# A change to a kernel

A Trainium2 kernel in raw Bass. Each change is traced through the code before it is run; then its result is given, and at the end why.

## The inputs

From the reference program:

~~~python
D_MODEL = 1024
BATCH = 1
SEQ = 1024
DEPTH = 2
HEAD_DIM = 128
HEADS_PER_GROUP = 4
ATT_PATTERNS = ((128, 1), (512, 4), (2048, 16))
N_GROUPS = 3
N_ATT_HEADS = N_GROUPS * HEADS_PER_GROUP
ATT_QKV_WIDTH = N_ATT_HEADS * HEAD_DIM
ATT_OUT_WIDTH = HEADS_PER_GROUP * HEAD_DIM
ATT_BLOCK = 64
NEG_INF = -1e30
LRU_WIDTH = D_MODEL
LRU_BLOCKS = 4
LRU_BLOCK_WIDTH = LRU_WIDTH // LRU_BLOCKS
CONV_WIDTH = 4
CONV_LEFT = 2
RG_C = 8.0
NORM_EPS = 1e-6
IN_WIDTH = 3 * ATT_QKV_WIDTH + ATT_OUT_WIDTH + 2 * LRU_WIDTH + 2 * D_MODEL
kernel_name = "hybrid_dilated_attn_rglru_encoder"
_drawn_inputs = setup_inputs
def setup_inputs(seed: int = 0) -> dict:
    key = jax.random.key(seed)
    ks = jax.random.split(key, 16)
    f32 = jnp.float32
    nrm = lambda k, shp, scale: jax.random.normal(k, shp, f32) * scale
    a_init = jax.random.uniform(ks[11], (DEPTH, 2, LRU_WIDTH), f32, 0.9, 0.999)
    p0 = a_init ** (1.0 / RG_C)
    return {
        "x": nrm(ks[0], (BATCH, SEQ, D_MODEL), 1.0),
        "norm_g": 1.0 + nrm(ks[1], (DEPTH, D_MODEL), 0.1),
        "w_in": nrm(ks[2], (DEPTH, D_MODEL, IN_WIDTH), D_MODEL ** -0.5),
        "b_gate": nrm(ks[3], (DEPTH, 2 * D_MODEL), 0.1),
        "conv_w": nrm(ks[4], (DEPTH, CONV_WIDTH, LRU_WIDTH), CONV_WIDTH ** -0.5),
        "conv_b": nrm(ks[5], (DEPTH, LRU_WIDTH), 0.05),
        "rg_w_a": nrm(ks[6], (DEPTH, 2, LRU_BLOCKS, LRU_BLOCK_WIDTH, LRU_BLOCK_WIDTH), LRU_BLOCK_WIDTH ** -0.5),
        "rg_b_a": nrm(ks[7], (DEPTH, 2, LRU_WIDTH), 0.1),
        "rg_w_x": nrm(ks[8], (DEPTH, 2, LRU_BLOCKS, LRU_BLOCK_WIDTH, LRU_BLOCK_WIDTH), LRU_BLOCK_WIDTH ** -0.5),
        "rg_b_x": nrm(ks[9], (DEPTH, 2, LRU_WIDTH), 0.1),
        "rg_lam": jnp.log(p0) - jnp.log1p(-p0),
        "w_o_att": nrm(ks[12], (DEPTH, ATT_OUT_WIDTH, D_MODEL), ATT_OUT_WIDTH ** -0.5),
        "w_o_lru": nrm(ks[13], (DEPTH, LRU_WIDTH, D_MODEL), LRU_WIDTH ** -0.5),
        "w_out": nrm(ks[14], (DEPTH, D_MODEL, D_MODEL), D_MODEL ** -0.5),
        "final_g": 1.0 + nrm(ks[15], (D_MODEL,), 0.1),
    }
def setup_inputs(seed=0):
    import zlib
    import numpy as np
    out = dict(_drawn_inputs(seed))
    spreads = {}
    factors = {'rg_b_a': 5.793, 'rg_b_x': 3.164}
    for name, (base, spread) in spreads.items():
        noise = np.random.default_rng([zlib.crc32(name.encode()), seed]).standard_normal(out[name].shape)
        drawn = base * np.exp(spread * noise) if base else spread * noise
        out[name] = __import__('jax').numpy.asarray(drawn.astype(out[name].dtype))
    for name, factor in factors.items():
        out[name] = (out[name] * factor).astype(out[name].dtype)
    return out
~~~

## The kernel

This version passes the check below. Parts that the changes do not touch are left out, as marked.

~~~python
from contextlib import ExitStack
import numpy as np
import concourse.bass as bass
from concourse import mybir
ALU = mybir.AluOpType
ACT = mybir.ActivationFunctionType
F32 = mybir.dt.float32
F32R = mybir.dt.float32r
P = 128
D_MODEL, SEQ, DEPTH = 1024, 1024, 2
KT = D_MODEL // P
HALF = 512
# ... lines 13 to 25 left out
PHASES = (("PRE", 1), ("LRU", 3), ("LRUL", 1), ("LMIX", 2), ("LMIXL", 1), ("QK", 1), ("ATT", 3), ("ATTL", 1),
          ("AMIX", 3), ("AMIXL", 1), ("WOUT", 3), ("WOUTL", 1))
def phases(**n):
    return {name: n.get(name, 0) for name, _ in PHASES}
JOBS = phases(PRE=2, LRU=6, LRUL=8, LMIX=4, LMIXL=4, QK=2, ATT=10, ATTL=10, AMIX=4, AMIXL=2, WOUT=2, WOUTL=2)
N_JOBS = sum(JOBS[name] * times for name, times in PHASES)
class Count:
    def __init__(self, sem, per, head=0, by=1):
        self.sem, self.per, self.head, self.by = sem, per, head, by
# ... lines 35 to 39 left out
    def after(self, l, phase, i, k):
        return (l * self.layer + i * self.per[phase] + (self.start[phase] + k)) * self.by + self.head
# ... lines 42 to 78 left out
        jobs += [("w_o_lru", m * P) for m in outs] + [gate(1, m) for m in gates]
    jobs += [qkv(0, 0, 0), qkv(1, 0, 0)]
    for h in range(HEADS_PER_GROUP):
        jobs += [qkv(2, 0, h)] + [qkv(w, g, h) for g in (1, 2) for w in range(3)] + [("w_in", 3 * QKV + h * HEAD_DIM)]
        jobs += [qkv(0, 0, h + 1), qkv(1, 0, h + 1)] if h + 1 < HEADS_PER_GROUP else [gate(0, 0), gate(0, 1)]
    for i in range(KT // 2):
        jobs += [("w_o_att", (2 * i + t) * P) for t in range(2)]
        jobs += [gate(0, 2 * i + 2), gate(0, 2 * i + 3)] if 2 * i + 2 < KT else []
    return jobs + [("w_out", m * P) for m in range(KT)]
def build(nc, xT, blocks, params, norm_table, bias_table, identity, outT):
    with ExitStack() as ctx:
        names = [0]
        def sem(name):
            names[0] += 1
            return ctx.enter_context(nc.semaphore(name))
        def count(name, head=0, by=1, **per):
            return Count(sem(name), phases(**per), head, by)
        def counts(name, head=0, by=1, **per):
            return Count(sem(name), per, head, by)
        half_jobs = {name: n // 2 for name, n in JOBS.items()}
        dense = dict(JOBS, LRU=4, LRUL=6)
        raw_in = [counts(f"raw_in{p}", by=16, **half_jobs) for p in range(2)]
        w_hi = counts("w_hi", **JOBS)
        w_lo = counts("w_lo", head=2, **JOBS)
        job_done = counts("job_done", **dense)
        rg_done = count("rg_done", LRU=8, LRUL=8)
        norm_done = count("norm_done", PRE=2)
        x_used = count("x_used", PRE=KT - 1)
        pair_free = [
            count("pair_free0", head=1, PRE=1, LRU=4, LRUL=5, LMIX=2, LMIXL=2, QK=1, ATT=5, ATTL=5, AMIX=2, AMIXL=1,
                  WOUT=1, WOUTL=1),
            count("pair_free1", head=1, PRE=1, LRU=4, LRUL=5, LMIX=2, LMIXL=2, QK=1, ATT=6, ATTL=6, AMIX=2, AMIXL=1,
                  WOUT=1, WOUTL=1),
            count("pair_free2", head=1, PRE=1, LRU=2, LRUL=2),
            count("pair_free3", head=1, PRE=1, LRU=2, LRUL=2, ATT=2, ATTL=2),
        ]
        bank_free = [count(f"bank_free{n}", head=1, ATT=BANK_USES // 2, ATTL=BANK_USES // 2) for n in range(2)]
        x_in = [sem(f"x_in{n}") for n in range(KT)]
        sq_ready = count("sq_ready", head=KT, WOUT=2, WOUTL=2)
        sumsq_step = count("sumsq_step", head=KT + 1, WOUT=2, WOUTL=2, AMIXL=1)
        xg_hi = count("xg_hi", head=KT, WOUT=2, WOUTL=2)
        xg_lo = count("xg_lo", head=KT, WOUT=2, WOUTL=2)
        norm_step = count("norm_step", PRE=2)
        xf_ready = count("xf_ready", PRE=KT)
        xh_ready = count("xh_ready", PRE=KT)
# ... lines 124 to 130 stand in the diff
        x_scaled = count("x_scaled", PRE=1)
        conv_step = count("conv_step", PRE=6, LRU=4)
        xc_hi = count("xc_hi", PRE=2, LRU=2)
        xc_lo = count("xc_lo", PRE=2, LRU=2)
        silu_tanh = count("silu_tanh", LRU=2, LRUL=2, ATT=1, ATTL=1)
        decay_ready = count("decay_ready", LRU=4, LRUL=4)
        half_decay = count("half_decay", LRU=4, LRUL=4)
        root_ready = count("root_ready", LRU=4, LRUL=4)
        rec_step = count("rec_step", LRU=20, LRUL=20)
        y_hi = count("y_hi", LRU=2, LRUL=2)
        y_lo = count("y_lo", head=1, LRU=2, LRUL=2)
        unit_ready = count("unit_ready", ATT=BANK_USES, ATTL=BANK_USES)
        qkv_ready = count("qkv_ready", QK=2, ATT=9, ATTL=7)
        bias_in = count("bias_in", head=16, by=16, ATT=1, ATTL=1)
        max_out = count("max_out", by=16, ATT=8, ATTL=8)
        max_in = count("max_in", by=16, ATT=1, ATTL=1)
        max_step = count("max_step", ATT=3, ATTL=3)
        negmax_out = count("negmax_out", by=16, ATT=1, ATTL=1)
        negmax_in = [count(f"negmax_in{g}", by=16, ATT=(3, 3, 2)[g], ATTL=(3, 3, 2)[g]) for g in range(N_GROUPS)]
        exp_done = count("exp_done", ATT=N_UNITS, ATTL=N_UNITS)
        den_out = count("den_out", by=16, ATT=8, ATTL=8)
        den_in = count("den_in", by=16, ATT=1, ATTL=1)
        den_step = count("den_step", ATT=3, ATTL=3)
        rden_out = count("rden_out", by=16, ATT=1, ATTL=1)
        rden_in = count("rden_in", by=16, ATT=1, ATTL=1)
        pv_done = count("pv_done", ATT=3, ATTL=3)
        asm_step = count("asm_step", head=1, ATT=3, ATTL=3)
        asm_start = count("asm_start", ATT=1, ATTL=1)
        ya_hi = count("ya_hi", ATT=1, ATTL=1)
        ya_lo = count("ya_lo", ATT=1, ATTL=1)
        mix_done = count("mix_done", AMIX=2, AMIXL=2)
        mh_ready = count("mh_ready", AMIXL=KT)
        ml_dve = count("ml_dve", AMIXL=len(ML_DVE))
        ml_pool = count("ml_pool", AMIXL=len(ML_POOL))
        xold_in = [count(f"xold_in{p}", by=16, WOUT=1, WOUTL=1) for p in range(2)]
        const_in = sem("const_in")
        started = sem("started")
        out_done = sem("out_done")
        KB = 1024
        base = (nc.sbuf_base + 63) // 64 * 64
        at = [base]
        def place(name, shape, dtype=F32, offset=None):
            size = int(np.prod(shape[1:])) * 4
            if offset is None:
                offset = at[0]
# ... lines 176 to 187 left out
        stream = place("stream", [P, KT, SEQ], offset=m_at)
# ... lines 189 to 224 left out
        par_all = place("par_all", [P, DEPTH, N_PAR])
# ... lines 226 to 229 left out
        norm_g = place("norm_g", [P, (DEPTH + 1) * KT])
# ... lines 231 to 240 left out
        kept = nc.dram_tensor("kept", [KT, P, SEQ], F32, kind="Internal").ap()
        max_d = nc.dram_tensor("max_d", [N_GROUPS, SEQ], F32, kind="Internal").ap()
        den_d = nc.dram_tensor("den_d", [N_GROUPS, SEQ], F32, kind="Internal").ap()
        negmax_d = nc.dram_tensor("negmax_d", [SEQ], F32, kind="Internal").ap()
        rden_d = nc.dram_tensor("rden_d", [1, SEQ], F32, kind="Internal").ap()
        def hold(engine, semaphore, value):
            if not isinstance(value, int):
                value = engine.to_reg(value)
            engine.wait_ge(started, 1)
            engine.wait_ge(semaphore, value)
        def one(i):
            return slice(i, i + 1) if isinstance(i, int) else bass.ds(i, 1)
        def col(table, i):
            return table[:, one(i)]
        def tile_of(tensor, i):
            return tensor[:, i, :] if isinstance(i, int) else tensor[:, bass.ds(i, 1), :].rearrange("p a s -> p (a s)")
        def stat_pieces(table, row, g):
            if g == 0:
                return [(table[:, 0:7], row[64:960].rearrange("(c p) -> p c", p=P)),
                        (table[0:64, 7:8], row[960:1024].rearrange("(p c) -> p c", c=1)),
                        (table[64:128, 7:8], row[0:64].rearrange("(p c) -> p c", c=1))]
            if g == 1:
                return [(table[:, 8:12], row[256:768].rearrange("(p r) -> p r", r=4)),
                        (table[0:64, 12:16], row[768:1024].rearrange("(p r) -> p r", r=4)),
                        (table[64:128, 12:16], row[0:256].rearrange("(p r) -> p r", r=4))]
            by_token = row.rearrange("(n b j) -> b n j", b=2, j=KT)
            return [(table[0:64, 16:24], by_token[0]), (table[64:128, 16:24], by_token[1])]
        def by_group(g, ap):
            if g == 0:
                return ap
            if g == 1:
                return ap.rearrange("p (n r) -> p r n", r=4)
            return ap.rearrange("p (n b j) -> p j b n", b=2, j=8)
        def in_group(g, ap):
            if g == 0:
                return ap
            if g == 1:
                return ap.rearrange("p (r n) -> p r n", r=4)
            return ap.rearrange("p (j b n) -> p j b n", b=2, j=8)
        block = ctx.enter_context(nc.Block())
        @block.sync
        def _(sp):
            for table, source in ((norm_g, norm_table), (ident, identity)):
                sp.dma_start(table[:], source).then_inc(const_in, 16)
            def load(l, phase, i, k, width=KT * P):
                start = JOBS_START[phase]
                j = l * N_JOBS + i * JOBS[phase] + (start + k)
# ... lines 288 to 307 stand in the diff
                    hold(sp, b.sem, b.after(l, phase, h, use // 2 + 1))
                for sbuf, dram in stat_pieces(rowmax, max_d[g], g):
                    sp.dma_start(dram, sbuf, allow_slow_non_contiguous=True).then_inc(max_out.sem, 16)
            def exchange_max(l, phase, h, next_bias):
                send_max(l, phase, h, 2)
                sp.dma_start(bias[:], next_bias).then_inc(bias_in.sem, 16)
                hold(sp, max_out.sem, max_out.after(l, phase, h, 8))
                sp.dma_start(stat_c[:], max_d.rearrange("g (p i) -> p g i", i=KT)).then_inc(max_in.sem, 16)
                hold(sp, max_step.sem, max_step.after(l, phase, h, 3))
                sp.dma_start(negmax_d.rearrange("(p i) -> p i", i=KT), stat_t[:, 2, :]).then_inc(negmax_out.sem, 16)
                hold(sp, negmax_out.sem, negmax_out.after(l, phase, h, 1))
                for g in range(N_GROUPS):
                    for sbuf, dram in stat_pieces(negmax, negmax_d, g):
                        sp.dma_start(sbuf, dram, allow_slow_non_contiguous=True).then_inc(negmax_in[g].sem, 16)
            def exchange_den(l, phase, h):
                for g in range(N_GROUPS):
                    hold(sp, exp_done.sem, exp_done.after(l, phase, h, UNITS_OF[g].stop))
                    for sbuf, dram in stat_pieces(den, den_d[g], g):
                        sp.dma_start(dram, sbuf, allow_slow_non_contiguous=True).then_inc(den_out.sem, 16)
                hold(sp, den_out.sem, den_out.after(l, phase, h, 8))
                sp.dma_start(stat_c[:], den_d.rearrange("g (p i) -> p g i", i=KT)).then_inc(den_in.sem, 16)
                hold(sp, den_step.sem, den_step.after(l, phase, h, 3))
                sp.dma_start(rden_d[0].rearrange("(p i) -> p i", i=KT), stat_t[:, 2, :]).then_inc(rden_out.sem, 16)
                hold(sp, rden_out.sem, rden_out.after(l, phase, h, 1))
                hold(sp, asm_step.sem, asm_step.after(l, phase, h, 0))
                sp.dma_start(rden[:], rden_d.broadcast_to([P, SEQ])).then_inc(rden_in.sem, 16)
            def loads(l, phase, i, ks, width=KT * P):
                for k in ks:
                    load(l, phase, i, k, width)
            def slot_loads(l, phase, h):
                loads(l, phase, h, range(2, 4))
                send_max(l, phase, h, 0)
                loads(l, phase, h, range(4, 7))
                send_max(l, phase, h, 1)
                loads(l, phase, h, range(7, 10))
            loads(0, "PRE", 0, range(1))
# ... lines 344 to 354 stand in the diff
                loads(l, "QK", 0, range(2))
                loads(l, "ATT", 0, range(2))
                slot_loads(l, "ATT", 0)
                with sp.Fori(0, 2) as h:
                    loads(l, "ATT", h + 1, range(1))
                    exchange_max(l, "ATT", h, bias_table[bass.ds(h + 1, 1)].rearrange("a p c -> (a p) c"))
                    loads(l, "ATT", h + 1, range(1, 2))
                    exchange_den(l, "ATT", h)
                    slot_loads(l, "ATT", h + 1)
                loads(l, "ATTL", 0, range(1))
                exchange_max(l, "ATT", 2, bias_table[3])
                loads(l, "ATTL", 0, range(1, 2))
                exchange_den(l, "ATT", 2)
                slot_loads(l, "ATTL", 0)
                loads(l, "AMIX", 0, range(1), ATT_OUT)
                exchange_max(l, "ATTL", 0, bias_table[0])
                loads(l, "AMIX", 0, range(1, 2), ATT_OUT)
                exchange_den(l, "ATTL", 0)
                loads(l, "AMIX", 0, range(2, 4))
                with sp.Fori(1, 3) as i:
# ... lines 375 to 389 stand in the diff
            def split_hi(l, phase, i, k, width=KT * P):
                r = raw_in[k % 2]
                act.wait_ge(r.sem, r.after(l, phase, i, k // 2 + 1))
                act.activation(wh[:, k % 2, 0:width], raw[:, k % 2, 0:width], ACT.Copy).then_inc(w_hi.sem, 1)
            def job(l, phase, i, k):
                act.wait_ge(job_done.sem, job_done.after(l, phase, i, k))
            def root_mean_square(l):
                act.wait_ge(norm_done.sem, norm_done.after(l, "PRE", 0, 1))
                act.activation(rms[:], pair[2][:, 0:KT], ACT.Sqrt, bias=eps[:], scale=1.0 / D_MODEL)\
                    .then_inc(pair_free[2].sem, 1)
            def take_x(l, t):
                job(l, "PRE", 0, t + 1)
                act.activation(xs[:, t, :], pair[t][:], ACT.Copy).then_inc(pair_free[t].sem, 1)
            def xn_hi(l, k):
                if k < KT - 1:
                    act.wait_ge(x_used.sem, x_used.after(l, "PRE", 0, k + 1))
                else:
                    job(l, "PRE", 0, 2)
                act.wait_ge(xf_ready.sem, xf_ready.after(l, "PRE", 0, k + 1))
                act.activation(xh[:, k, :], xf[:, k % 4, :], ACT.Copy).then_inc(xh_ready.sem, 1)
            def start_conv(l, phase, i, b, t):
                c = b * TPB + t
                act.activation(xc[:, t, :], xs[:, t, :] if phase == "PRE" else pair[t][:], ACT.Identity, scale=col(par, c + (PAR_CONV + 2 * KT)),
                               bias=col(par, c + PAR_CONV_B)).then_inc(conv_init.sem, 1)
            def split_xc(l, phase, i, b, t, frees):
                if phase == "PRE":
                    act.wait_ge(conv_step.sem, conv_step.after(l, phase, i, 3 * t + 3))
                else:
                    act.wait_ge(pair_free[t].sem, pair_free[t].after(l, phase, i, frees))
                act.activation(tile_of(yh, b * TPB + t), xc[:, t, :], ACT.Copy).then_inc(xc_hi.sem, 1)
            def square(tile, p, step, n):
                act.activation(sq[:, p, :], tile, ACT.Square).then_inc(sq_ready.sem, 1)
            def rec_tanh(l, phase, i, b, o):
                d, t, which = o // 4, o // 2 % 2, o % 2
                q = (2 + o) % 4
                to = ((root0, gated0), (root1, gated1))[d][which]
                act.wait_ge(rg_done.sem, rg_done.after(l, phase, i, o + 1))
                bias_at = b * TPB + ((HALF_RGA, HALF_RGX)[which] + d * KT + t)
                act.activation(to[:, t, :], pair[q][:], ACT.Tanh, scale=0.5, bias=col(half, bias_at))\
                    .then_inc(pair_free[q].sem, 1)
            def rec_decay(l, phase, i, b, d):
                root = (root0, root1)[d]
                for t in range(2):
                    q = (2 + d * 4 + t * 2) % 4
                    act.wait_ge(pair_free[q].sem, pair_free[q].after(l, phase, i, RG_FREES[d * 4 + t * 2]))
# ... lines 435 to 451 left out
            def merge_gate(l, branch, m, p):
                act.activation(tile_of(stream, m) if branch else gate[:, p, :], pair[p][:], ACT.Tanh, scale=0.5,
                               bias=col(half, m + (HALF_GATT, HALF_GLRU)[branch])).then_inc(pair_free[p].sem, 1)
            def lru(l, phase, i, b, last):
# ... lines 456 to 490 left out
                for t in range(2):
                    act.wait_ge(rec_step.sem, rec_step.after(l, phase, i, 18 + 2 * t))
                    act.activation(tile_of(yh, b * TPB + t), hsum[:, t, :], ACT.Copy).then_inc(y_hi.sem, 1)
# ... lines 494 to 536 left out
            def assemble(l, phase, h):
# ... lines 538 to 542 left out
                act.activation(tile_of(yah, slot), acc[:], ACT.Copy, scale=0.5).then_inc(ya_hi.sem, 1)
# ... lines 544 to 564 left out
                    merge_gate(l, 0, 1, 1)
                    split_hi(l, "AMIX", 0, 1, ATT_OUT)
                else:
                    qkv(l, phase, h, 8, "q", 0, qT, 0)
                    split_next(l, phase, h, 0)
                    qkv(l, phase, h, 9, "k", 0, kT, 1)
                    split_next(l, phase, h, 1)
                    assemble(l, phase, h)
            def split_merged(l, m):
                act.wait_ge(mix_done.sem, mix_done.after(l, "AMIX", 0, m + 1))
                act.activation(mh[:, m, :], stream[:, m, :], ACT.Copy).then_inc(mh_ready.sem, 1)
            def gain_hi(tile, n, gain):
                act.activation(tile_of(xh, n), tile, ACT.Copy, scale=col(norm_g, gain)).then_inc(xg_hi.sem, 1)
            def take_new(l, phase, i, p, n):
                act.wait_ge(sumsq_step.sem, sumsq_step.after(l, phase, i, p - 1))
                act.wait_ge(pair_free[p].sem, pair_free[p].after(l, phase, i, 1))
                gain_hi(tile_of(stream, n), n, l * KT + (KT + n))
                square(tile_of(stream, n), p, sq_ready, n)
            for n in range(KT):
                act.dma_start(stream[:, n, :], xT[n]).then_inc(x_in[n], 16)
            act.wait_ge(const_in, 48)
            for n in range(KT):
                if n == 2 or n == 5:
                    split_hi(0, "PRE", 0, n // 4)
                act.wait_ge(x_in[n], 16)
                gain_hi(stream[:, n, :], n, n)
                if n >= 2:
                    act.wait_ge(sumsq_step.sem, n)
                square(stream[:, n, :], n % 2, sq_ready, n)
            with act.Fori(0, DEPTH) as l:
                act.wait_ge(par_step.sem, par_step.after(l, "PRE", 0, 3))
                act.activation(lam_t[:, 1, :], lam_t[:, 0, :], ACT.Exp, scale=-1.0).then_inc(lam_exp.sem, 1)
                take_x(l, 0)
                split_hi(l, "LRU", 0, 0)
                root_mean_square(l)
                act.wait_ge(par_step.sem, par_step.after(l, "PRE", 0, 20))
                for k in range(KT):
                    xn_hi(l, k)
                    if k == 1:
                        act.wait_ge(x_scaled.sem, x_scaled.after(l, "PRE", 0, 1))
                        start_conv(l, "PRE", 0, 0, 0)
                    if k == 3:
                        take_x(l, 1)
                        split_hi(l, "LRU", 0, 1)
                act.wait_ge(pair_free[3].sem, pair_free[3].after(l, "PRE", 0, 1))
# ... lines 610 to 616 stand in the diff
                with act.Fori(0, 2) as i:
                    mix(l, "LMIX", i, 1)
                for k in range(4):
                    job(l, "LMIXL", 0, k + 1)
                    split_hi(l, ("LMIXL", "QK")[k // 2], 0, (k + 2) % 4)
                for p, (which, to) in enumerate((("q", qT), ("k", kT))):
                    qkv(l, "QK", 0, p, which, 0, to, p)
                    split_hi(l, "ATT", 0, p)
                with act.Fori(0, 3) as h:
                    attention(l, "ATT", h, False)
                attention(l, "ATTL", 0, True)
                with act.Fori(0, 3) as i:
                    mix(l, "AMIX", i, 0)
                for p in range(2):
                    for m in range(3 * p, 3 * p + 3):
                        split_merged(l, m)
                    job(l, "AMIXL", 0, p + 1)
                    split_hi(l, "WOUT", 0, p)
                split_merged(l, 6)
                split_merged(l, 7)
                with act.Fori(0, 3) as i:
                    for p in range(2):
                        job(l, "WOUT", i, p + 1)
                        split_next(l, "WOUT", i, p)
                        take_new(l, "WOUT", i, p, i * 2 + p)
                for p in range(2):
                    job(l, "WOUTL", 0, p + 1)
                    split_hi(l + 1, "PRE", 0, p)
                    take_new(l, "WOUTL", 0, p, KT - 2 + p)
            root_mean_square(DEPTH)
        @block.gpsimd
        def _(pool):
            pool.memset(eps[:], EPS).then_inc(w_lo.sem, 1)
            pool.memset(ones[:], 1.0).then_inc(w_lo.sem, 1)
            pool.memset(negmax[:], 0.0).then_inc(started, 1)
            def low(to, full, high, signal):
                pool.tensor_tensor(to, full, high.bitcast(F32), ALU.subtract).then_inc(signal.sem, 1)
            def split_lo(l, phase, i, k, width=KT * P):
                pool.wait_ge(w_hi.sem, w_hi.after(l, phase, i, k + 1))
                low(wl[:, k % 2, 0:width], raw[:, k % 2, 0:width], wh[:, k % 2, 0:width], w_lo)
            def split_next(l, phase, i, k, width=KT * P):
                pool.wait_ge(w_hi.sem, w_hi.after(l, phase, i + 1, k + 1))
                low(wl[:, k % 2, 0:width], raw[:, k % 2, 0:width], wh[:, k % 2, 0:width], w_lo)
            def low_xc(l, phase, i, b, t):
                pool.wait_ge(xc_hi.sem, xc_hi.after(l, phase, i, t + 1))
                low(tile_of(yl, b * TPB + t), xc[:, t, :], tile_of(yh, b * TPB + t), xc_lo)
            def low_y(l, phase, i, b, t):
                pool.wait_ge(y_hi.sem, y_hi.after(l, phase, i, t + 1))
                low(tile_of(yl, b * TPB + t), hsum[:, t, :], tile_of(yh, b * TPB + t), y_lo)
# ... lines 666 to 680 left out
            def clear_sum():
                pool.memset(sumsq[:], 0.0).then_inc(sumsq_step.sem, 1)
            def add_square(p, have, prior):
                pool.wait_ge(sq_ready.sem, have)
                pool.wait_ge(sumsq_step.sem, prior)
                pool.tensor_tensor(sumsq[:], sumsq[:], sq[:, p, :], ALU.add).then_inc(sumsq_step.sem, 1)
# ... lines 687 to 689 left out
            with pool.Fori(0, DEPTH) as l:
                split_lo(l, "LRU", 0, 0)
                for k in range(1, KT, 2):
                    pool.wait_ge(xh_ready.sem, xh_ready.after(l, "PRE", 0, k + 1))
                    low(xl[:, k, :], xf[:, k % 4, :], xh[:, k, :], xl_pool)
                    if k == 3:
                        split_lo(l, "LRU", 0, 1)
                for t in range(2):
                    low_xc(l, "PRE", 0, 0, t)
                with pool.Fori(0, 3) as b:
                    lru(l, "LRU", b, b, False)
                lru(l, "LRUL", 0, 3, True)
                with pool.Fori(0, 2) as i:
# ... lines 703 to 710 left out
                        split_lo(l, phase, 0, k)
                with pool.Fori(0, 3) as h:
                    for k in range(2, 10):
                        split_lo(l, "ATT", h, k)
                    for k in (0, 1):
                        split_next(l, "ATT", h, k)
                for k in range(2, 10):
                    split_lo(l, "ATTL", 0, k)
                for k in (0, 1):
                    split_lo(l, "AMIX", 0, k, ATT_OUT)
                with pool.Fori(0, 3) as i:
                    for k in (2, 3):
                        split_lo(l, "AMIX", i, k)
                    for k in (0, 1):
                        split_next(l, "AMIX", i, k, ATT_OUT)
                split_lo(l, "WOUT", 0, 0)
                hold(pool, job_done.sem, job_done.after(l, "AMIXL", 0, 2))
                for n, m in enumerate(ML_POOL):
                    pool.wait_ge(mh_ready.sem, mh_ready.after(l, "AMIXL", 0, m + 1))
                    low(ml[:, m, :], stream[:, m, :], mh[:, m, :], ml_pool)
                    if n == 0:
                        split_lo(l, "WOUT", 0, 1)
                clear_sum()
                with pool.Fori(0, 3) as i:
                    for p in range(2):
                        split_next(l, "WOUT", i, p)
                        add_square(p, sq_ready.after(l, "WOUT", i, p + 1), sumsq_step.after(l, "WOUT", i, p))
                for p in range(2):
                    add_square(p, sq_ready.after(l, "WOUTL", 0, p + 1), sumsq_step.after(l, "WOUTL", 0, p))
                    split_lo(l + 1, "PRE", 0, p)
        @block.vector
        def _(dve):
            for n, s in enumerate([pair_free[0], pair_free[1], pair_free[2], pair_free[3], bank_free[0], bank_free[1],
                                   y_lo, asm_step]):
                dve.memset(rowmax[:, n:n + 1], 0.0).then_inc(s.sem, 1)
            dve.wait_ge(const_in, 48)
            def gain_lo(tile, n, gain):
                dve.scalar_tensor_tensor(out=tile_of(xl, n), in0=tile, scalar=col(norm_g, gain),
                                         in1=tile_of(xh, n).bitcast(F32), op0=ALU.mult, op1=ALU.subtract)\
                    .then_inc(xg_lo.sem, 1)
            def normalise(l, final=False):
                dve.wait_ge(pair_free[2].sem, pair_free[2].after(l, "PRE", 0, 1))
                dve.reciprocal(rinv[:], rms[:]).then_inc(norm_step.sem, 1)
                dve.wait_ge(norm_step.sem, norm_step.after(l, "PRE", 0, 1))
                dve.tensor_tensor(diag[:], ident[:].unsqueeze(1).broadcast_to([P, KT, P]),
# ... lines 756 to 761 stand in the diff
                                                 op0=ALU.mult, op1=ALU.mult).then_inc(fin_ready, 1)
                    return
                dve.wait_ge(pair_free[0].sem, pair_free[0].after(l, "PRE", 0, 1))
                dve.tensor_tensor(xs[:, 0, :], xs[:, 0, :], pair[3][:], ALU.mult).then_inc(x_scaled.sem, 1)
                for k in range(KT):
                    if k >= 4 and k % 2:
                        dve.wait_ge(xl_pool.sem, xl_pool.after(l, "PRE", 0, k // 2 - 1))
                    elif k >= 4:
                        dve.wait_ge(xl_dve.sem, xl_dve.after(l, "PRE", 0, k // 2 - 1))
                    dve.scalar_tensor_tensor(out=xf[:, k % 4, :], in0=stream[:, k, :], scalar=col(norm_g, l * KT + k),
                                             in1=pair[3][:], op0=ALU.mult, op1=ALU.mult).then_inc(xf_ready.sem, 1)
                    if k % 2:
                        dve.wait_ge(xh_ready.sem, xh_ready.after(l, "PRE", 0, k))
                        dve.tensor_tensor(xl[:, k - 1, :], xf[:, (k - 1) % 4, :], xh[:, k - 1, :].bitcast(F32),
                                          ALU.subtract).then_inc(xl_dve.sem, 1)
                dve.wait_ge(pair_free[1].sem, pair_free[1].after(l, "PRE", 0, 1))
                dve.tensor_tensor(xs[:, 1, :], xs[:, 1, :], pair[3][:], ALU.mult).then_inc(pair_free[3].sem, 1)
            def prepare(l):
                n = [1]
                def step(instruction):
                    instruction.then_inc(par_step.sem, 1)
                    n[0] += 1
                    dve.wait_ge(par_step.sem, par_step.after(l, "PRE", 0, n[0]))
                dve.wait_ge(par_step.sem, par_step.after(l, "PRE", 0, 1))
                lam = par[:, PAR_LAM:PAR_LAM + 2 * KT]
                step(dve.tensor_scalar(half[:], par[:, PAR_GATE:PAR_GATE + N_HALF], 0.5, None, ALU.mult))
                step(dve.scalar_tensor_tensor(out=lam_t[:, 0, :], in0=lam, scalar=-1.0, in1=lam, op0=ALU.mult,
                                              op1=ALU.max))
                step(dve.tensor_scalar(lam_t[:, 5, :], lam, -1.0, 0.0, ALU.mult, ALU.max))
                dve.wait_ge(lam_exp.sem, lam_exp.after(l, "PRE", 0, 1))
                step(dve.tensor_scalar(lam_t[:, 2, :], lam_t[:, 1, :], 2.0, None, ALU.add))
                step(dve.reciprocal(lam_t[:, 3, :], lam_t[:, 2, :]))
                step(dve.tensor_tensor(lam_t[:, 2, :], lam_t[:, 3, :], lam_t[:, 1, :], ALU.mult))
                step(dve.tensor_tensor(lam_t[:, 3, :], lam_t[:, 2, :], lam_t[:, 2, :], ALU.mult))
                step(dve.tensor_scalar(lam_t[:, 4, :], lam_t[:, 3, :], 1.0 / 17, None, ALU.mult))
                for odd in range(15, 1, -2):
                    step(dve.scalar_tensor_tensor(out=lam_t[:, 4, :], in0=lam_t[:, 4, :], scalar=1.0 / odd,
                                                  in1=lam_t[:, 3, :], op0=ALU.add, op1=ALU.mult))
                step(dve.scalar_tensor_tensor(out=lam_t[:, 4, :], in0=lam_t[:, 4, :], scalar=1.0, in1=lam_t[:, 2, :],
                                              op0=ALU.add, op1=ALU.mult))
                step(dve.scalar_tensor_tensor(out=lam_t[:, 3, :], in0=lam_t[:, 4, :], scalar=2.0, in1=lam_t[:, 5, :],
                                              op0=ALU.mult, op1=ALU.add))
                step(dve.tensor_scalar(decay_k[:], lam_t[:, 3, :], -4.0, None, ALU.mult))
                step(dve.tensor_scalar(half_k[:], lam_t[:, 3, :], 2.0, None, ALU.mult))
                assert n[0] == 20
# ... lines 807 to 821 left out
                def after(k):
                    dve.wait_ge(rec_step.sem, rec_step.after(l, phase, i, k))
# ... lines 824 to 868 left out
            def mix_lru(l, phase, i, k, m):
# ... lines 870 to 872 left out
                dve.scalar_tensor_tensor(out=tile_of(stream, m), in0=tile_of(stream, m), scalar=1.0, in1=pair[p][:],
                                         op0=ALU.add, op1=ALU.mult).then_inc(pair_free[p].sem, 1)
            def mix_att(l, phase, i, p, m):
# ... lines 876 to 880 left out
                dve.tensor_tensor(tile_of(stream, m), tile_of(stream, m), gate[:, p, :], ALU.add)\
                    .then_inc(mix_done.sem, 1)
            def score_rows(l, phase, h, g):
                for n, u in enumerate(UNITS_OF[g]):
                    use = SCORES_AT[g] + n
                    hold(dve, unit_ready.sem, unit_ready.after(l, phase, h, use + 1))
# ... lines 887 to 902 left out
            def attention(l, phase, h, last):
# ... lines 904 to 939 left out
                dve.scalar_tensor_tensor(out=tile_of(yal, slot), in0=acc[:], scalar=0.5,
                                         in1=tile_of(yah, slot).bitcast(F32), op0=ALU.mult, op1=ALU.subtract)\
                    .then_inc(ya_lo.sem, 1)
            def merged_lo(l, m):
                dve.wait_ge(mh_ready.sem, mh_ready.after(l, "AMIXL", 0, m + 1))
                dve.tensor_tensor(ml[:, m, :], stream[:, m, :], mh[:, m, :].bitcast(F32), ALU.subtract)\
                    .then_inc(ml_dve.sem, 1)
            def add_residual(l, phase, i, p, n):
                dve.wait_ge(job_done.sem, job_done.after(l, phase, i, p + 1))
                dve.wait_ge(xold_in[p].sem, xold_in[p].after(l, phase, i, 1))
                dve.scalar_tensor_tensor(out=tile_of(stream, n), in0=pair[p][:], scalar=0.5, in1=xold[:, p, :],
                                         op0=ALU.mult, op1=ALU.add).then_inc(pair_free[p].sem, 1)
                dve.wait_ge(xg_hi.sem, xg_hi.after(l, phase, i, p + 1))
                gain_lo(tile_of(stream, n), n, l * KT + (KT + n))
            for n in range(KT):
                dve.wait_ge(xg_hi.sem, n + 1)
                gain_lo(stream[:, n, :], n, n)
                dve.wait_ge(sq_ready.sem, n + 1)
                dve.wait_ge(sumsq_step.sem, n + 1)
                dve.tensor_tensor(sumsq[:], sumsq[:], sq[:, n % 2, :], ALU.add).then_inc(sumsq_step.sem, 1)
            with dve.Fori(0, DEPTH) as l:
                dve.tensor_copy(par[:], tile_of(par_all, l)).then_inc(par_step.sem, 1)
# ... lines 962 to 965 left out
                with dve.Fori(0, 3) as b:
                    lru(l, "LRU", b, b, False)
                lru(l, "LRUL", 0, 3, True)
                with dve.Fori(0, 2) as i:
# ... lines 970 to 973 left out
                with dve.Fori(0, 3) as h:
                    attention(l, "ATT", h, False)
                attention(l, "ATTL", 0, True)
                with dve.Fori(0, 3) as i:
# ... lines 978 to 983 left out
                with dve.Fori(0, 3) as i:
                    for p in range(2):
                        add_residual(l, "WOUT", i, p, i * 2 + p)
                for p in range(2):
                    add_residual(l, "WOUTL", 0, p, KT - 2 + p)
            normalise(DEPTH, final=True)
        @block.tensor
        def _(pe):
            def product(out, k, high, low, ks, begin=True, end=True, ready=None):
                for n in ks:
# ... lines 994 to 996 left out
                    for w, x, first, final in ((wh, high, True, False), (wh, low, False, False), (wl, high, False, True)):
                        for s in range(2):
                            token = slice(s * HALF, (s + 1) * HALF)
                            e = pe.matmul(out[:, token], w[:, k % 2, columns], x[:, n, token],
                                          start=begin and first and n == ks[0],
# ... lines 1002 to 1008 left out
            def sum_squares(l):
                pe.wait_ge(sumsq_step.sem, sumsq_step.after(l, "PRE", 0, 0))
                for n in range(2):
                    pe.wait_ge(bank_free[n].sem, bank_free[n].after(l, "PRE", 0, 0))
                pe.wait_ge(pair_free[2].sem, pair_free[2].after(l, "PRE", 0, 0))
# ... lines 1014 to 1017 left out
                pe.wait_ge(norm_step.sem, norm_step.after(l, "PRE", 0, 2))
                pe.wait_ge(pair_free[3].sem, pair_free[3].after(l, "PRE", 0, 0))
# ... lines 1020 to 1022 left out
            def rg(l, phase, i, b, d):
                k = 2 + d
                pe.wait_ge(w_lo.sem, w_lo.after(l, phase, i, k + 1))
                for t in range(2):
                    for which in range(2):
# ... lines 1028 to 1030 left out
                        for n in range(TPB):
                            at_w = which * 2 * BLOCK_W + n * BLOCK_W + t * P
                            for w, x, first, final in ((wh, yh, True, False), (wh, yl, False, False),
                                                       (wl, yh, False, True)):
                                for s in range(2):
                                    token = slice(s * HALF, (s + 1) * HALF)
                                    if isinstance(b, int):
                                        moving = x[:, b * TPB + n, token]
                                    else:
                                        moving = x[:, bass.ds(b * TPB + n, 1), token].rearrange("p a s -> p (a s)")
                                    e = pe.matmul(pair[(2 + o) % 4][:, token], w[:, k % 2, at_w:at_w + P], moving,
                                                  start=first and n == 0, stop=final and n == TPB - 1)
                        e.then_inc(rg_done.sem, 1)
            def lru(l, phase, i, b, last, ready=None):
                for k in range(2):
                    dense(l, phase, i, k, 0, ready=ready if k == 0 else None)
                if last:
                    pe.wait_ge(xc_lo.sem, xc_lo.after(l, "LRUL", 0, 0))
# ... lines 1049 to 1057 left out
            def score(l, phase, h, g):
                for n, u in enumerate(UNITS_OF[g]):
                    use = SCORES_AT[g] + n
                    bank_use(l, phase, h, use)
                    for _, kind, idx, column, width, stat in UNITS[u]:
# ... lines 1063 to 1070 left out
                        else:
                            first, end = idx * length, (idx + 1) * length
                            pe.matmul(out[0:64, :], qT[:, end - 64:end], kT[:, end - P:end], start=True, stop=True)
                            e = pe.matmul(out[64:128, :], qT[:, first:first + 64], kT[:, first:first + P],
# ... lines 1075 to 1159 left out
            def out_job(l, i):
                pe.wait_ge(w_lo.sem, w_lo.after(l, "WOUT", i, 1))
                pe.wait_ge(pair_free[0].sem, pair_free[0].after(l, "WOUT", i, 0))
# ... lines 1163 to 1174 left out
            with pe.Fori(0, DEPTH) as l:
                def xg_ready(n):
                    pe.wait_ge(xg_lo.sem, xg_lo.after(l, "PRE", 0, n + 1 - KT))
                def xn_ready(n):
                    s = (xl_dve, xl_pool)[n % 2]
                    pe.wait_ge(s.sem, s.after(l, "PRE", 0, n // 2 + 1))
                dense(l, "PRE", 0, 0, 0, ready=xg_ready)
                sum_squares(l)
                pe.wait_ge(w_lo.sem, w_lo.after(l, "PRE", 0, 2))
                pe.wait_ge(pair_free[1].sem, pair_free[1].after(l, "PRE", 0, 0))
# ... lines 1185 to 1189 left out
                with pe.Fori(0, 3) as b:
                    lru(l, "LRU", b, b, False, xn_ready)
                lru(l, "LRUL", 0, 3, True)
                hold(pe, y_lo.sem, y_lo.after(l, "LMIX", 0, 0))
                with pe.Fori(0, 2) as i:
# ... lines 1195 to 1202 left out
                hold(pe, pair_free[2].sem, pair_free[2].after(l, "QK", 0, 0))
                with pe.Fori(0, 3) as h:
                    attention(l, "ATT", h, False)
                attention(l, "ATTL", 0, True)
                hold(pe, ya_lo.sem, ya_lo.after(l, "AMIX", 0, 0))
                with pe.Fori(0, 3) as i:
# ... lines 1209 to 1214 left out
                with pe.Fori(0, 3) as i:
                    out_job(l, i)
                    dense(l, "WOUT", i, 1, 0, mh, ml)
                for k in range(2):
                    dense(l, "WOUTL", 0, k, 0, mh, ml)
            sum_squares(DEPTH)
            spread_inverse(DEPTH)
# ... lines 1222 to 1249 left out
def kernel(x, norm_g, w_in, b_gate, conv_w, conv_b, rg_w_a, rg_b_a, rg_w_x, rg_b_x, rg_lam, w_o_att, w_o_lru, w_out,
# ... lines 1251 to 1256 left out
    blocks = np.zeros((DEPTH * N_JOBS + JOBS["PRE"], P, KT * P), np.float32)
    for l in range(DEPTH):
# ... lines 1259 to 1266 left out
    params = np.stack([np.concatenate([_columns(np.asarray(v)[l]) for v in
                                       (conv_w, conv_b, b_gate, rg_b_a, rg_b_x, rg_lam)], axis=1)
                       for l in range(DEPTH)], axis=1)
# ... lines 1270 to 1284 left out
~~~

## The check

Each version is built for the chip and then run in the instruction-level simulator with its race detector on. The run must end, and the outputs must be finite and agree with the reference within bounds. A version can fail by a data race, a semaphore race, a deadlock, NaN or inf, wrong values, a read of memory that it has not written, or a refusal by the build. The simulator fills memory that was never written with NaN and refuses most reads of bytes that still belong to an earlier tile.

## Change 1, to the kernel above

~~~diff
--- before.py
+++ after.py
@@ -124,7 +124,7 @@
         xl_dve = count("xl_dve", PRE=KT // 2)
         xl_pool = count("xl_pool", PRE=KT // 2)
         fin_ready = sem("fin_ready")
-        x_kept = count("x_kept", by=16, PRE=KT)
+        x_kept = count("x_kept", head=16 * KT, by=16, WOUT=2, WOUTL=2)
         par_step = count("par_step", PRE=20)
         lam_exp = count("lam_exp", PRE=1)
         conv_init = count("conv_init", PRE=2, LRU=2)
@@ -288,20 +288,17 @@
                 hold(sp, w_lo.sem, w_lo.after(l, phase, i, k - 1))
                 src = blocks[j] if isinstance(j, int) else blocks[bass.ds(j, 1)].rearrange("a p c -> (a p) c")
                 sp.dma_start(raw[:, k % 2, 0:width], src[:, 0:width]).then_inc(raw_in[k % 2].sem, 16)
-            def keep_stream(l):
-                hold(sp, sumsq_step.sem, sumsq_step.after(l, "PRE", 0, 0))
-                for n in range(KT):
-                    sp.dma_start(kept[n], stream[:, n, :]).then_inc(x_kept.sem, 16)
-            def load_old(l, phase, i):
+            def keep(n):
+                kept_n = kept[n] if isinstance(n, int) else kept[bass.ds(n, 1)].rearrange("a p s -> (a p) s")
+                sp.dma_start(kept_n, tile_of(stream, n)).then_inc(x_kept.sem, 16)
+            def load_old(l, phase, i, first):
                 for p in range(2):
-                    if phase == "WOUT":
-                        hold(sp, pair_free[p].sem, pair_free[p].after(l, phase, i, 0))
-                        n = i * 2 + p
-                    else:
-                        hold(sp, pair_free[p].sem, pair_free[p].after(l, phase, 0, 0))
-                        n = KT - 2 + p
+                    hold(sp, pair_free[p].sem, pair_free[p].after(l, phase, i, 0))
+                    n = KT - 2 + p if phase == "WOUTL" else i * 2 + p
                     src = kept[n] if isinstance(n, int) else kept[bass.ds(n, 1)].rearrange("a p s -> (a p) s")
                     sp.dma_start(xold[:, p, :], src).then_inc(xold_in[p].sem, 16)
+                    if not first:
+                        keep(n - 2)
             def send_max(l, phase, h, g):
                 for use in range(SCORES_AT[g] + len(UNITS_OF[g]) - 2, SCORES_AT[g] + len(UNITS_OF[g])):
                     b = bank_free[use % 2]
@@ -344,11 +341,15 @@
             sp.dma_start(par_all[:], params).then_inc(const_in, 16)
             loads(0, "PRE", 0, range(1, 2))
             sp.dma_start(bias[:], bias_table[0]).then_inc(bias_in.sem, 16)
+            for n in range(KT):
+                sp.wait_ge(x_in[n], 16)
+                keep(n)
             with sp.Fori(0, DEPTH) as l:
-                keep_stream(l)
+                loads(l, "LRU", 0, range(2))
                 with sp.Fori(0, 3) as b:
-                    loads(l, "LRU", b, range(6))
-                loads(l, "LRUL", 0, range(8))
+                    loads(l, "LRU", b, range(2, 6))
+                    loads(l, "LRU", b + 1, range(2))
+                loads(l, "LRUL", 0, range(2, 8))
                 with sp.Fori(0, 2) as i:
                     loads(l, "LMIX", i, range(4))
                 loads(l, "LMIXL", 0, range(4))
@@ -375,15 +376,21 @@
                     loads(l, "AMIX", i, range(2), ATT_OUT)
                     loads(l, "AMIX", i, range(2, 4))
                 loads(l, "AMIXL", 0, range(2), ATT_OUT)
-                with sp.Fori(0, 3) as i:
+                loads(l, "WOUT", 0, range(2))
+                load_old(l, "WOUT", 0, True)
+                with sp.Fori(1, 3) as i:
                     loads(l, "WOUT", i, range(2))
-                    load_old(l, "WOUT", i)
+                    load_old(l, "WOUT", i, False)
                 loads(l, "WOUTL", 0, range(2))
-                load_old(l, "WOUTL", 0)
+                load_old(l, "WOUTL", 0, False)
                 loads(l + 1, "PRE", 0, range(2))
+                for p in range(2):
+                    hold(sp, pair_free[p].sem, pair_free[p].after(l, "WOUTL", 0, 1))
+                    keep(KT - 2 + p)
             for n in range(KT):
                 sp.wait_ge(fin_ready, n + 1)
                 sp.dma_start(outT[n], stream[:, n, :]).then_inc(out_done, 16)
+            sp.wait_ge(x_kept.sem, x_kept.after(DEPTH, "PRE", 0, 0))
             sp.wait_ge(out_done, 16 * KT)
         @block.scalar
         def _(act):
@@ -610,7 +617,7 @@
                 start_conv(l, "PRE", 0, 0, 1)
                 for t in range(2):
                     split_xc(l, "PRE", 0, 0, t, 0)
-                act.wait_ge(x_kept.sem, x_kept.after(l, "PRE", 0, KT))
+                act.wait_ge(x_kept.sem, x_kept.after(l, "PRE", 0, 0))
                 with act.Fori(0, 3) as b:
                     lru(l, "LRU", b, b, False)
                 lru(l, "LRUL", 0, 3, True)
@@ -756,6 +763,7 @@
                                   rinv[:].unsqueeze(2).broadcast_to([P, KT, P]), ALU.mult).then_inc(norm_step.sem, 1)
                 dve.wait_ge(norm_done.sem, norm_done.after(l, "PRE", 0, 2))
                 if final:
+                    dve.wait_ge(x_kept.sem, x_kept.after(l, "PRE", 0, 0))
                     for k in range(KT):
                         dve.scalar_tensor_tensor(out=stream[:, k, :], in0=stream[:, k, :],
                                                  scalar=col(norm_g, DEPTH * KT + k), in1=pair[3][:],
~~~

### Trace

**Step 1. The hunks.**
- `x_kept`: was 8 increments in PRE with no head; now `head=16 * KT`, `WOUT=2`, `WOUTL=2`, still by 16.
- `keep_stream` goes, with its hold on `sumsq_step`. `keep(n)` copies one `stream` tile to `kept[n]`. `load_old` gains `first` and calls `keep(n - 2)`.
- SP prologue: eight waits on `x_in[n]`, each followed by `keep(n)`. LRU loads are regrouped.
- SP tail: WOUT trip 0 is peeled, the loop runs 1 to 2, and `keep(6)` and `keep(7)` follow holds on `pair_free`. A wait on `x_kept` comes at the end.
- ScalarE waits for `x_kept.after(l, "PRE", 0, 0)` before LRU.
- VectorE waits on `x_kept` in the final `normalise`.

**Step 2. The counts of `x_kept`.** `phases` fills the other names with 0, so PRE has per 0 and start 0. WOUT stands three times in PHASES and WOUTL once, so a layer is 3*2+2 = 8. `after(l, "PRE", 0, 0)` is (8l)*16+128, giving 128, 256 and 384 for l = 0, 1 and 2. The increments are 8 in the prologue, then per layer `keep(0)` to `keep(3)` in trips 1 and 2, `keep(4)` and `keep(5)` in WOUTL, and `keep(6)` and `keep(7)` at the end. That is 8 per layer, 24 in all, 24*16 = 384. The final waits are met exactly.

**Step 3. Can a later copy help an earlier wait?** The DMA page of the Trainium skill, "DMA: Bandwidth & Descriptors", warns that DMAs sharing a semaphore fill each other's partial counts. Every wait here asks for the total of all copies issued so far. At l = 0 the value 128 needs all eight prologue copies, unless a ninth can start first. The ninth is `keep(0)` at WOUT trip 1, behind `pair_free[0].after(0, "WOUT", 1, 0)`. That increment comes from `add_residual`, fed by PE products of `mh`, which ScalarE writes long after its own wait for 128. At l = 1 the same chain protects 256. No foreign increment can stand in.

**Step 4. Prologue reads.** `act.dma_start(stream[:, n, :], xT[n]).then_inc(x_in[n], 16)` writes tile n; `sp.wait_ge(x_in[n], 16)` waits for the full count of that one DMA before `keep(n)`. Before the loop ScalarE and VectorE only read `stream`, and GpSimd does not touch it. ScalarE issues all eight input DMAs before its first wait, so SP cannot block for ever here. PRE jobs 0 and 1 are already loaded before these waits.

**Step 5. Does `keep(n - 2)` read a finished tile?**
- First trip, i = 1, p = 0: n = 2. The hold is `pair_free[0].after(l, "WOUT", 1, 0)`, reached by the one increment of trip 0 on `scalar_tensor_tensor(out=tile_of(stream, n) ...)` with n = 0. Tile 0 is written. For p = 1 it is tile 1 and `pair_free[1]`.
- Last trip, i = 2: n = 4 and 5, tiles 2 and 3 were written in trip 1.
- WOUTL: n = 6 and 7, the hold `after(l, "WOUTL", 0, 0)` counts trip 2, so tiles 4 and 5 are ready.
- End: `after(l, "WOUTL", 0, 1)` counts the increment that writes tiles 6 and 7.

Each WOUT tile is written once in the phase, and `gain_lo`, `square` and `gain_hi` only read it. The shift by two matches the shift of one trip.

**Step 6. Is `kept[n - 2]` overwritten while it is still being loaded?** The old value travels by `sp.dma_start(xold[:, p, :], src)` with `xold_in[p]`. `add_residual` executes `dve.wait_ge(xold_in[p].sem, ...)` before the instruction that increments `pair_free[p]`. SP holds that increment before `keep`, so the load of `kept[0]` has landed when `keep(0)` is issued. For `kept[6]` and `kept[7]` the WOUTL load and the hold with k = 1 give the same chain. The adjacent load in one trip touches `kept[n]`, two rows away, so queue order is not needed.

**Step 7. Are the reads of `kept` in the next WOUT ordered behind the copies?** SP itself has no wait on `x_kept` inside the loop, and its queue order alone does not order a read behind an earlier write. ScalarE's wait for 128 or 256 covers all eight rows. `load_old(l, "WOUT", 0, True)` holds `pair_free[0].after(l, "WOUT", 0, 0)`, which needs the merge work of AMIX, itself fed by ScalarE after that wait. The order is carried across engines.

**Step 8. Who overwrites `stream` while a copy reads it?** In layer l+1 PRE, `normalise` only reads it and writes `xf` and `xs`. `merge_gate` writes `stream` for branch 1, after ScalarE's wait; `mix_lru` rewrites it after that tanh. A buffer overlaid on `stream` would be covered in lines 176 to 224, which are left out. The wait stands in the same ScalarE place, and the old copies were in flight in this same window, so the exposed writers are no more than before. The final in-place multiply is a new risk: no ScalarE wait follows layer 1. `dve.wait_ge(x_kept.sem, x_kept.after(l, "PRE", 0, 0))` with l = DEPTH is 384 and closes it before k = 0.

**Step 9. What the removed hold carried.** `hold(sp, sumsq_step.sem, ...)` ordered SP behind the stream loads and squares. The following SP work is LRU loads into `raw`, held by `w_lo.after(..., k - 1)`. GpSimd's `low` waits for `w_hi` before it increments `w_lo`, so both readers of the slot are finished. `raw` does not depend on the lost hold.

**Step 10. The regrouped LRU loads.** Before the loop come jobs 0 and 1 of b = 0; trip b gives 2 to 5 and then b+1's 0 and 1. At b = 2 the index is start+18+k, the start of LRUL, since LRU holds 3*6 = 18 jobs. LRUL then takes 2 to 7. Job order and slots k % 2 are unchanged. `loads(l, "ATT", h + 1, ...)` already uses this form of expression. The peeled WOUT makes trips 0, 1 and 2 once each.

**Step 11. Does the SP tail close a cycle?** The hold for `keep(6)` needs WOUTL job 0, whose weights were loaded before. ScalarE does `split_hi(l + 1, "PRE", 0, p)` before `take_new`, and SP issues those PRE loads before the new holds. Their own `w_lo` needs are WOUTL's splits, issued by GpSimd in the last WOUT trip. VectorE's `add_residual` increments `pair_free[p]` before waiting for `xg_hi`. Next-layer LRU loads stand behind the holds, but WOUTL needs none of them. For l = 1 the PRE block index is within `DEPTH * N_JOBS + JOBS["PRE"]`. No cycle.

**Step 12. Operands.** `kept[bass.ds(n, 1)].rearrange(...)` is the source form of `load_old`, now used as destination; `tile_of(stream, n)` gives [P, SEQ] for register n. `n - 2` is at least 0 as i starts at 1. Whether the builder's range of that difference is computed so is not printed; a residual doubt. The DMA moves SBUF to DRAM with partitions in dim 0, fp32 to fp32, so no cast is asked of SP.

**Step 13. Weighing.** No fault was met. The riskiest new access is `keep(n - 2)`, reading a tile and replacing its old DRAM copy; `hold(sp, pair_free[p].sem, pair_free[p].after(l, phase, i, 0))` closes both directions. The second is the final multiply, closed by the wait for 384. The forecast is that the version should pass, with a small doubt over hidden overlays and register subtraction.

Verdict before the run: it passes the check (chance of passing: 88 in 100).

### Result

The version passed the check.

## Why change 1 passed

A near version failed with a data race:

~~~text
RaceCondition: Single-core race (core 0)
WRITE(stream_54) without proper synchronization with prior op READ(stream_54) that updates x_kept to 368, but this WRITE only waited on x_kept >= 352. The prior op is SDMA packets on HWDGE queue of SP (qSPDynamicHW) engines 0,1,2,3,4,5,6,7,8,9,10,11,12,13,14,15 (#492 on engine 0).
Prior Instruction I-1272 :  SP DMACopy wait:S[pair_free0]>=R[SP_tmp_1268] out=[dt.float32@kept_set+786432:[[1024, 128], [1, 1024]]] in=[dt.float32@stream_54_set+6144:[[8192, 128], [1, 1024]]] queue=qSPDynamicHW mode=Copy oob_is_err=True cce_op=AluOpType.bypass single_packet=False ant_dge_precooked=True  update:S[x_kept]+=16
[cut]
~~~

From that version to this one:

~~~diff
--- before.py
+++ after.py
@@ -764,4 +764,5 @@
                 dve.wait_ge(norm_done.sem, norm_done.after(l, "PRE", 0, 2))
                 if final:
+                    dve.wait_ge(x_kept.sem, x_kept.after(l, "PRE", 0, 0))
                     for k in range(KT):
                         dve.scalar_tensor_tensor(out=stream[:, k, :], in0=stream[:, k, :],
~~~

The weakest place is the last pass of layer 1. `keep(KT - 2 + p)` copies `stream` tiles 6 and 7 to `kept` at the end, and `normalise(DEPTH, final=True)` then multiplies `stream` in place. SP issues the copies after holding `pair_free[p]`, but that orders only the start of each copy behind the tile's earlier write. Nothing there tells VectorE that the copy has finished reading.

`dve.wait_ge(x_kept.sem, x_kept.after(l, "PRE", 0, 0))` does. With `l = DEPTH` it asks for 128 + 16·16 = 384, the total of 8 + 8 + 8 copies.

The near version lacks exactly this line. Its message names a read of `stream_54_set+6144`, which is 6·1024, into `kept_set+786432`, which is 6·131072: `keep(6)`. Its value 368 is 23·16, so it is layer 1's copy. The printed part does not name the instruction of the unordered WRITE, but after that copy the only printed write to tile 6 of `stream` is the final multiply on it, which overlaps the copy's read. Why the detector credits that write with 352 is not shown.

The rule comes from the message: a write is in order once its engine has waited for the count that the reading DMA brings, itself or through another engine that waited for it. The Trainium skill's DMA page agrees that only the full completion count shows a DMA is done. A chip run of either version: not run.

The trace in hindsight. The forecast was right. Step 8 decided it: it singled out the final in-place multiply and closed it with the wait for 384, the very line the near version lacks. Step 2's recount holds: 128, 256 and 384 for the three values of l, and 24 copies in all.

Step 8's remark on buffers overlaid on `stream` rested on left-out lines, and step 7 named AMIX work whose lines are partly left out. The pass settles, for the build and simulator only, the doubts over hidden overlays and over `n - 2` with a register index in step 12.

To carry over. When DMA copies out of a buffer are moved to the end of a loop body, find the next writer of that buffer after the last trip too, and check that its engine has waited for the full count of those copies, itself or through another engine that waited for it, since a wait that stands ahead of the copies in the loop does not cover those of the last trip.
